# A change to a kernel

A Trainium2 kernel in Tile for eight cores. Each change is traced through the code before it is run; then its result is given, and at the end why.

## The inputs

From the reference program:

~~~python
D_MODEL = 1024
BATCH = 1
SEQ = 1024
DEPTH = 1
DN_HEADS = 8
DN_DK = 128
DN_DV = 128
DN_CONV = 4
DN_CHUNK = 64
DIL_GROUPS = ((128, 1), (512, 4), (2048, 16))
DIL_HEADS = 4
DIL_DH = 128
ATT_BLOCK = 128
NORM_EPS = 1e-6
N_DIL = len(DIL_GROUPS)
DN_QK_W = DN_HEADS * DN_DK
DN_V_W = DN_HEADS * DN_DV
DIL_W = DIL_HEADS * DIL_DH
PROJ_SIZES = (DN_QK_W, DN_QK_W, DN_V_W, DN_V_W, DN_HEADS, DN_HEADS,
              N_DIL * DIL_W, N_DIL * DIL_W, N_DIL * DIL_W, DIL_W, D_MODEL, D_MODEL)
PROJ_W = sum(PROJ_SIZES)
kernel_name = "hybrid_deltanet_dilated_alibi_block"
_drawn_inputs = setup_float32
def setup_float32(seed: int = 0) -> dict:
    key = jax.random.key(0)
    ks = jax.random.split(key, 12)
    f32 = jnp.float32
    x = jax.random.normal(ks[0], (BATCH, SEQ, D_MODEL), f32)
    norm_w = 1.0 + 0.01 * jax.random.normal(ks[1], (DEPTH, D_MODEL), f32)
    w_in = jax.random.normal(ks[2], (DEPTH, D_MODEL, PROJ_W), f32) * D_MODEL ** -0.5
    conv_w = jax.random.normal(ks[3], (DEPTH, DN_CONV, 2 * DN_QK_W + DN_V_W), f32) * DN_CONV ** -0.5
    a_log = jnp.log(jax.random.uniform(ks[4], (DEPTH, DN_HEADS), f32, 1.0, 16.0))
    dt = jnp.exp(jax.random.uniform(ks[5], (DEPTH, DN_HEADS), f32, np.log(1e-3), np.log(1e-1)))
    dt_bias = dt + jnp.log(-jnp.expm1(-dt))
    dn_norm_w = 1.0 + 0.01 * jax.random.normal(ks[6], (DEPTH, DN_DV), f32)
    w_o_dn = jax.random.normal(ks[7], (DEPTH, DN_V_W, D_MODEL), f32) * DN_V_W ** -0.5
    w_o_dil = jax.random.normal(ks[8], (DEPTH, DIL_W, D_MODEL), f32) * DIL_W ** -0.5
    w_out = jax.random.normal(ks[9], (DEPTH, D_MODEL, D_MODEL), f32) * D_MODEL ** -0.5
    final_norm_w = 1.0 + 0.01 * jax.random.normal(ks[10], (D_MODEL,), f32)
    return {"x": x, "norm_w": norm_w, "w_in": w_in, "conv_w": conv_w, "a_log": a_log,
            "dt_bias": dt_bias, "dn_norm_w": dn_norm_w, "w_o_dn": w_o_dn, "w_o_dil": w_o_dil,
            "w_out": w_out, "final_norm_w": final_norm_w}
def setup_float32(seed=0):
    import zlib
    import numpy as np
    out = dict(_drawn_inputs(seed))
    spreads = {}
    factors = {'norm_w': 8.0, 'dn_norm_w': 8.0, 'final_norm_w': 5.84}
    for name, (base, spread) in spreads.items():
        noise = np.random.default_rng([zlib.crc32(name.encode()), seed]).standard_normal(out[name].shape)
        drawn = base * np.exp(spread * noise) if base else spread * noise
        out[name] = __import__('jax').numpy.asarray(drawn.astype(out[name].dtype))
    for name, factor in factors.items():
        out[name] = (out[name] * factor).astype(out[name].dtype)
    return out
def setup_inputs():
    return {k: jnp.asarray(v).astype(jnp.bfloat16) for k, v in setup_float32(0).items()}
~~~

## The kernel

This version passes the check below. Parts that the changes do not touch are left out, as marked.

~~~python
import numpy as np
import concourse.bass as bass
from concourse import mybir
BF = mybir.dt.bfloat16
F32 = mybir.dt.float32
F16 = mybir.dt.float16
ACTF = mybir.ActivationFunctionType
ALU = mybir.AluOpType
AX = mybir.AxisListType
EPS = 1e-6
C_QA, C_KA, C_VA, C_ZA, C_BA = 0, 1024, 2048, 3072, 4096
C_QB, C_KB, C_VB, C_ZB, C_GA, C_GB = 4112, 5648, 7184, 8720, 9232, 10256
LEVELS = (2, 4, 8, 16, 32, 64)
def input_shard_spec():
    return {}
def _tables():
    import ml_dtypes
    bf = ml_dtypes.bfloat16
    t = np.arange(128)
    ident = np.eye(128, dtype=np.float32)
    minc = (t[:, None] <= t[None, :]).astype(np.float32)
    msx = (t[:, None] > t[None, :]).astype(np.float32)
# ... lines 23 to 29 stand in the diff
        i, j = t[:, None], t[None, :]
        lv.append(((i // (2 * b) == j // (2 * b)) & ((i // b) % 2 == 1) & ((j // b) % 2 == 0)).astype(np.uint16))
    masks = np.concatenate([lv[0]] + [m.T for m in lv[1:]], axis=1).astype(np.uint16)
    BIG = 1e30
    L = np.arange(128)
    d0 = np.zeros((2, 2, 128, 1152), np.float32)
    keys = (np.arange(8)[:, None] * 128 + tok[None, :]).reshape(-1)
    for par in range(2):
        for a in range(2):
            r = par + 2 * a
            dA = (r + 4 * L)[:, None] - keys[None, 0:512]
            dB = (r + 4 * L + 512)[:, None] - keys[None, 384:1024]
            d = np.concatenate([dA, dB], axis=1)
            d0[par, a] = np.where((d >= 0) & (d <= 128), d, BIG)
    def g1(lq, lk):
        d = lq[:, None] - lk[None, :]
        return np.where((d >= 0) & (d <= 128), d, BIG)
    def g2(lq, lk):
        d = lq[:, None] - lk[None, :]
        ok = (d >= 0) & (d % 4 == 0) & (d // 4 <= 128)
        return np.where(ok, d // 4, BIG)
    L2 = np.arange(256)
    d12 = np.concatenate([g1(L, L), g1(L + 128, L2), g2(L, L), g2(L + 128, L2)], axis=1)
    sl = 2.0 ** (-8.0 * np.arange(1, 13) / 12)
    dil = (1, 4, 16)
    slopes = np.zeros((8, 128, 3), np.float32)
    for p in range(8):
        for g in range(3):
            slopes[p, :, g] = -sl[g * 4 + p // 2] * dil[g]
    return sq, sqf, masks, d0.astype(bf), d12.astype(bf), slopes
def kernel(tc, ins, outs):
    nc = tc.nc
    x, w_in = ins["x"][0], ins["w_in"][0]
    out = outs[0][0]
    sq_np, sqf_np, mk_np, d0_np, d12_np, slopes_np = _tables()
    sq_d = nc.inline_tensor(sq_np, "c_sq")
    sqf_d = nc.inline_tensor(sqf_np, "c_sqf")
    mk_d = nc.inline_tensor(mk_np, "c_mk")
    d0_d = nc.inline_tensor(d0_np, "c_d0")
    d12_d = nc.inline_tensor(d12_np, "c_d12")
    sl_d = nc.inline_tensor(slopes_np, "c_sl")
    pid = nc.partition_id()
    hd = nc.snap(pid // 2)
    par = nc.snap(pid % 2)
    NL = 1 + len(LEVELS)
    import contextlib
    es = contextlib.ExitStack()
    with es:
        const = es.enter_context(tc.sbuf_pool(name="const", bufs=1))
# ... lines 79 to 86 stand in the diff
        def PB(shape, dt=F32):
            return psB.tile(shape, dt, name="pb", tag="pb")
# ... lines 89 to 95 stand in the diff
        def load_x(n):
            nc.sync.dma_start(out=xs[:, n, :], in_=x[n * 128:(n + 1) * 128, :])
        def load_cols(t, col):
            nc.sync.dma_start(out=t, in_=w_in.rearrange("(k p) c -> p k c", p=128)[:, :, col])
        dnww = big.tile([128, 4, 8, 128], BF, name="dnww", tag="dnw")
        wk_a, wv_a, wq_a, wz_a = (dnww[:, i] for i in range(4))
        wba = const.tile([128, 8, 16], BF, name="wba")
# ... lines 103 to 117 stand in the diff
        nc.scalar.dma_start(out=hp[:, 0:1], in_=ins["a_log"][0:1, bass.ds(pid, 1)].to_broadcast([128, 1]))
        nc.scalar.dma_start(out=hp[:, 1:2], in_=ins["dt_bias"][0:1, bass.ds(pid, 1)].to_broadcast([128, 1]))
        nc.sync.dma_start(out=sqf[:], in_=sqf_d[:, :])
        load_cols(wv_a, bass.ds(C_VA + pid * 128, 128))
        nc.sync.dma_start(out=mk[:], in_=mk_d[:, :])
        load_cols(wq_a, bass.ds(C_QA + pid * 128, 128))
        nc.scalar.dma_start(out=dnw[:], in_=ins["dn_norm_w"].rearrange("o c -> c o"))
        attw = big.tile([128, 10, 8, 128], BF, name="attw", tag="attw")
        for g in range(3):
            load_cols(attw[:, g], bass.ds(C_QB + g * 512 + hd * 128, 128))
            load_cols(attw[:, 3 + g], bass.ds(C_KB + g * 512 + hd * 128, 128))
            if g == 0:
                load_cols(wz_a, bass.ds(C_ZA + pid * 128, 128))
        for g in range(3):
            load_cols(attw[:, 6 + g], bass.ds(C_VB + g * 512 + hd * 128, 128))
        load_cols(attw[:, 9], bass.ds(C_ZB + hd * 128, 128))
        wqb, wkb, wvb, wzb = [attw[:, i] for i in range(3)], [attw[:, 3 + i] for i in range(3)], [attw[:, 6 + i] for i in range(3)], attw[:, 9]
        d0 = const.tile([128, 2, 1152], BF, name="d0")
        for a in range(2):
            nc.sync.dma_start(out=d0[:, a, :], in_=d0_d[bass.ds(par, 1), a].rearrange("o p f -> (o p) f"))
        d12 = const.tile([128, 768], BF, name="d12")
        nc.sync.dma_start(out=d12[:], in_=d12_d[:, :])
        slope = const.tile([128, 3], F32, name="slope")
        nc.sync.dma_start(out=slope[:], in_=sl_d[bass.ds(pid, 1)].rearrange("o p f -> (o p) f"))
        wg = [big.tile([128, 8, 1024], BF, name="wga", tag="xs"), big.tile([128, 8, 1024], BF, name="wgb", tag="wgb")]
        for i in range(2):
            for k in range(0, 8, 4):
                nc.sync.dma_start(out=wg[i][:, k:k + 4, :], in_=w_in[k * 128:(k + 4) * 128, C_GA + i * 1024:C_GA + i * 1024 + 1024].rearrange("(k p) c -> p k c", p=128))
        xo = big.tile([128, 1024], BF, name="xo")
        for c in range(4):
# ... lines 148 to 155 stand in the diff
        nc.gpsimd.memset(mh[:], -0.5)
        ones = const.tile([128, 128], BF, name="ones")
        nc.gpsimd.memset(ones[:], 1.0)
        onesf = const.tile([128, 128], F32, name="onesf")
        nc.gpsimd.memset(onesf[:], 1.0)
        id16 = const.tile([128, 128], F16, name="id16")
        nc.gpsimd.tensor_copy(out=id16[:], in_=ident)
        identb = ident.unsqueeze(1).to_broadcast([128, 4, 128])
        Tb = [big.tile([128, 4, 128], BF, name=f"Tb{hf}") for hf in range(2)]
        Qb = [[big.tile([128, 4, 128], BF, name=f"Qb{hf}_{i}") for i in range(NL - 1)] for hf in range(2)]
        def after(inst, prev):
            tc.add_manual_dep(inst.ins, prev.ins.name, mybir.DependencyInfo(mybir.DependencyClass.NoSync, mybir.DependencyReason.DATA), reason="order")
            return inst
        def rsqrt(dst, src, n):
            return nc.gpsimd.tensor_tensor(out=dst, in0=src, in1=mh[:, 0:n], op=ALU.pow)
        hT = big.tile([128, 8, 1024], F16, name="hT", tag="hT")
        nwf = const.tile([128, 8], F32, name="nwf")
        nc.gpsimd.tensor_copy(out=nwf[:], in_=nw[:])
        ev_i = 0
        for qr in range(4):
            dgs = []
            for n in (2 * qr, 2 * qr + 1):
                ss = sm.tile([128, 1], F32, name="ss")
                junk = wk.tile([128, 1024], BF, name="junk", tag="t2k")
                if n in (1, 3, 5):
                    nc.vector.scalar_tensor_tensor(out=junk[:], in0=xs[:, n, :], scalar=1.0, in1=xs[:, n, :], op0=ALU.mult, op1=ALU.mult, accum_out=ss[:])
                else:
                    nc.scalar.activation(junk[:], xs[:, n, :], ACTF.Square, accum_out=ss[:])
                rs = sm.tile([128, 1], F32, name="rs")
                nc.gpsimd.tensor_scalar(out=rs[:], in0=ss[:], scalar1=1.0 / 1024, scalar2=EPS, op0=ALU.mult, op1=ALU.add)
                last_rs = rsqrt(rs[:], rs[:], 1)
                dgn = sm.tile([128, 128], F16, name="dgn")
                nc.vector.tensor_scalar(out=dgn[:], in0=perm, scalar1=rs[:], scalar2=None, op0=ALU.mult)
                dgs.append(dgn)
            for j in range(4):
                pt = (PA if j % 2 == 0 else PB)([128, 2, 2, 128])
                for k2 in range(2):
                    for n2 in range(2):
                        nc.tensor.matmul(pt[:, k2, n2, :], xs[:, 2 * qr + n2, (2 * j + k2) * 128:(2 * j + k2 + 1) * 128], dgs[n2][:], start=True, stop=True)
                for k2 in range(2):
                    k = 2 * j + k2
                    o = hT[:, k, qr * 256:(qr + 1) * 256]
                    i_ = pt[:, k2].rearrange("p n c -> p (n c)")
                    if ev_i % 2:
                        nc.scalar.activation(o, i_, ACTF.Copy, scale=nwf[:, k:k + 1])
                    else:
                        last_ev = nc.vector.tensor_scalar(out=o, in0=i_, scalar1=nwf[:, k:k + 1], scalar2=None, op0=ALU.mult)
                    ev_i += 1
        wbas = const.tile([128, 8, 2], BF, name="wbas")
        nc.vector.tensor_copy(out=wbas[:], in_=wba[:].rearrange("p k (s h) -> p k s h", s=2)[:, :, :, bass.ds(pid, 1)].rearrange("p k s o -> p k (s o)"))
# ... lines 206 to 217 stand in the diff
                p = PA([128, 512])
# ... lines 219 to 224 stand in the diff
                for i in range(4):
                    o = 5 + i + hf * 512
                    nc.tensor.matmul(p[:], dg[:, idx * 4 + i, :], u[:, o:o + 512], start=(i == 0), stop=(i == 3))
                th = wk.tile([128, 512], BF, name="th")
# ... lines 229 to 235 stand in the diff
                nc.tensor.matmul(pba[:, n, :], hT[:, k, n * 128:(n + 1) * 128], wbas[:, k, :], start=(k == 0), stop=(k == 7))
        bap = const.tile([128, 16], F32, name="bap")
# ... lines 238 to 245 stand in the diff
        nc.vector.tensor_copy(out=hpf[:], in_=hp[:])
        beta = const.tile([128, 8], F32, name="beta")
        nc.scalar.activation(beta[:], ba[:, :, 0], ACTF.Tanh, scale=0.5)
        nc.vector.tensor_scalar(out=beta[:], in0=beta[:], scalar1=0.5, scalar2=0.5, op0=ALU.mult, op1=ALU.add)
        ea = const.tile([128, 1], F32, name="ea")
        nc.scalar.activation(ea[:], hpf[:, 0:1], ACTF.Exp)
        av = const.tile([128, 8], F32, name="av")
        nc.vector.tensor_scalar(out=av[:], in0=ba[:, :, 1], scalar1=hpf[:, 1:2], scalar2=None, op0=ALU.add)
        ab = const.tile([128, 8], F32, name="ab")
        nc.scalar.activation(ab[:], av[:], ACTF.Abs)
        nc.scalar.activation(ab[:], ab[:], ACTF.Exp, scale=-1.0)
        nc.scalar.activation(ab[:], ab[:], ACTF.Ln, bias=1.0)
        sp = const.tile([128, 8], F32, name="sp")
# ... lines 259 to 343 stand in the diff
            p = PB([128, 4, 128], BF)
            for c in range(4):
                nc.tensor.transpose(p[:, c, :], t[:, c, :], ident)
            u = wk.tile([128, 4, 128], BF, name=f"U{hf}")
            nc.scalar.copy(u[:], p[:])
            T[hf], U[hf] = t, u
        for i in range(1, NL):
            for hf in range(2):
                t, u = T[hf], U[hf]
                p = PB([128, 4, 128])
                for c in range(4):
                    nc.tensor.matmul(p[:, c, :], NN[:, hf * 4 + c, :], u[:, c, :], start=True, stop=True)
                q_ = Qb[hf][i - 1]
                nc.vector.copy_predicated(out=q_[:], mask=lvm[i], data=p[:])
                p = PB([128, 4, 128])
                for c in range(4):
                    nc.tensor.matmul(p[:, c, :], t[:, c, :], q_[:, c, :], start=True, stop=True)
                un = wk.tile([128, 4, 128], BF, name=f"U{hf}")
                nc.scalar.copy(un[:], p[:])
                if i < NL - 1:
                    p = PB([128, 4, 128])
                    for c in range(4):
                        nc.tensor.matmul(p[:, c, :], q_[:, c, :], t[:, c, :], start=True, stop=True)
                    tn = wk.tile([128, 4, 128], BF, name=f"T{hf}")
# ... lines 368 to 378 stand in the diff
            for k in range(8):
                nc.tensor.matmul(p[:], wz_a[:, k, :], hT[:, k, hf * 512:(hf + 1) * 512], start=(k == 0), stop=(k == 7))
            th = wk.tile([128, 512], BF, name="th")
            nc.scalar.activation(th[:], p[:], ACTF.Tanh, scale=0.5)
            nc.vector.scalar_tensor_tensor(out=zT[:, hf * 512:(hf + 1) * 512], in0=th[:], scalar=1.0, in1=p[:], op0=ALU.add, op1=ALU.mult)
# ... lines 384 to 428 stand in the diff
        tile_mesh_alltoall_device(tc, oaG[:], oaT[:], replica_groups=RG)
        hTp = big.tile([128, 8, 2, 256], F16, name="hTp")
        for k in range(8):
            nc.vector.tensor_copy(out=hTp[:, k].rearrange("p a (n l) -> p n a l", n=8), in_=hT[:, k].rearrange("p (n a q l) -> p q n a l", n=8, a=2, q=2)[:, bass.ds(par, 1)].rearrange("p q n a l -> p (q n) a l"))
        qb, kb, vv = [], [], []
        for g_ in range(3):
            p = PA([128, 512])
            for k in range(8):
                nc.tensor.matmul(p[:], wqb[g_][:, k, :], hTp[:, k].rearrange("p a l -> p (a l)"), start=(k == 0), stop=(k == 7))
# ... lines 438 to 456 stand in the diff
            p = PA([128, 4, 128])
            for c in range(4):
                n = hf * 4 + c
                for k in range(8):
                    nc.tensor.matmul(p[:, c, :], hT[:, k, n * 128:(n + 1) * 128], wvb[0][:, k, :], start=(k == 0), stop=(k == 7))
            nc.vector.tensor_copy(out=t[:, hf * 4:hf * 4 + 4, :], in_=p[:])
        vv.append(t)
        for g_ in (1, 2):
            p = PA([128, 4, 128])
            for c in range(4):
                for k in range(8):
                    nc.tensor.matmul(p[:, c, :], hTp[:, k, c // 2, (c % 2) * 128:(c % 2 + 1) * 128], wvb[g_][:, k, :], start=(k == 0), stop=(k == 7))
            t = big.tile([128, 4, 128], BF, name=f"vb{g_}")
            nc.vector.tensor_copy(out=t[:], in_=p[:])
            vv.append(t)
        zb = big.tile([128, 4, 128], BF, name="zb")
        p = PA([128, 4, 128])
        for c in range(4):
            for k in range(8):
                nc.tensor.matmul(p[:, c, :], hTp[:, k, c // 2, (c % 2) * 128:(c % 2 + 1) * 128], wzb[:, k, :], start=(k == 0), stop=(k == 7))
        th = wk.tile([128, 4, 128], BF, name="th")
        nc.scalar.activation(th[:], p[:], ACTF.Tanh, scale=0.5)
        nc.vector.scalar_tensor_tensor(out=zb[:], in0=th[:], scalar=1.0, in1=p[:], op0=ALU.add, op1=ALU.mult)
        obS = big.tile([128, 8, 2, 32], BF, name="obS")
        for a in range(2):
            for B in range(2):
                q0, q1, q2 = (qb[i][:, a, B * 128:(B + 1) * 128] for i in range(3))
                n0, nk = (512, 128) if B == 0 else (640, 256)
                W = n0 + 2 * nk
                ks = 0 if B == 0 else 384
                s = wk.tile([128, 1152], F32, name="s")
                pieces = [(q0, kb[0][:, ks:ks + 512], d0[:, a, B * 512:B * 512 + 512], 0, 512, 0)]
                if B:
                    pieces.append((q0, kb[0][:, ks + 512:ks + 640], d0[:, a, 1024:1152], 512, 128, 0))
                o1 = 0 if B == 0 else 128
                pieces.append((q1, kb[1][:, a, 0:nk], d12[:, o1:o1 + nk], n0, nk, 1))
                pieces.append((q2, kb[2][:, a, 0:nk], d12[:, 384 + o1:384 + o1 + nk], n0 + nk, nk, 2))
                for qq, kk, dd, off, wd, g_ in pieces:
                    p = PC([128, 512])
                    nc.tensor.matmul(p[:, 0:wd], qq, kk, start=True, stop=True)
                    nc.vector.scalar_tensor_tensor(out=s[:, off:off + wd], in0=dd, scalar=slope[:, g_:g_ + 1], in1=p[:, 0:wd], op0=ALU.mult, op1=ALU.add)
                nm = sm.tile([128, 1], F32, name="nm")
                nc.vector.tensor_reduce(out=nm[:], in_=s[:, 0:W], axis=AX.X, op=ALU.max, negate=True)
                pr = wk.tile([128, 1152], F16, name="pr", tag="hx")
                den = sm.tile([128, 1], F32, name="den")
                nc.scalar.activation(pr[:, 0:W], s[:, 0:W], ACTF.Exp, bias=nm[:], accum_out=den[:])
                rd = sm.tile([128, 1], F32, name="rd")
                nc.vector.reciprocal(rd[:], den[:])
                nb = W // 128
                pT = wk.tile([128, 9, 128], F16, name="pT", tag="t2k")
                for b0 in range(0, nb, 8):
                    b1 = min(nb, b0 + 8)
                    p = PC([128, 8, 128], F16)
# ... lines 510 to 513 left out
                for g_ in (1, 2):
                    vl += [vv[g_][:, a * 2 + i, :] for i in range(nk // 128)]
                po = PC([128, 128])
                for b in range(nb):
                    nc.tensor.matmul(po[:], pT[:, b, :], vl[b], start=(b == 0), stop=(b == nb - 1))
                ob = sm.tile([128, 128], BF, name="ob")
                nc.vector.scalar_tensor_tensor(out=ob[:], in0=po[:], scalar=rd[:], in1=zb[:, a * 2 + B, :], op0=ALU.mult, op1=ALU.mult)
                pt = PC([128, 128], BF)
                nc.tensor.transpose(pt[:], ob[:], ident)
                nc.scalar.activation(obS[:, 4 * B:4 * B + 4, a, :], pt[:].rearrange("p (s l) -> p s l", s=4), ACTF.Copy, scale=0.5)
# ... lines 524 to 529 left out
        wou = big.tile([128, 8, 1024], BF, name="wou", tag="hT")
        nc.sync.dma_start(out=wou[:], in_=ins["w_out"][0].rearrange("(k p) c -> p k c", p=128))
        hTo = big.tile([128, 8, 128], F16, name="hTo")
        nc.vector.tensor_copy(out=hTo[:], in_=hT[:, :, bass.ds(pid * 128, 128)])
        tg = big.tile([128, 16, 128], BF, name="tg", tag="tg")
        for q4 in range(4):
            p = PA([128, 4, 128])
# ... lines 537 to 540 left out
            nc.scalar.activation(tg[:, q4 * 4:q4 * 4 + 4, :], p[:], ACTF.Tanh, scale=0.5)
        mT = big.tile([128, 8, 128], BF, name="mT", tag="s_q")
        for q2_ in range(2):
            pa_ = PA([128, 4, 128])
            pb_ = PA([128, 4, 128])
# ... lines 546 to 554 left out
            sl = slice(q2_ * 4, q2_ * 4 + 4)
            m1 = wk.tile([128, 4, 128], F32, name="m1", tag="s")
            nc.vector.scalar_tensor_tensor(out=m1[:], in0=tg[:, 8 + q2_ * 4:12 + q2_ * 4, :], scalar=1.0, in1=pb_[:], op0=ALU.add, op1=ALU.mult)
            m2 = wk.tile([128, 4, 128], F32, name="m2", tag="s")
            nc.vector.scalar_tensor_tensor(out=m2[:], in0=tg[:, sl, :], scalar=1.0, in1=pa_[:], op0=ALU.add, op1=ALU.mult)
            nc.vector.tensor_tensor(out=mT[:, sl, :], in0=m1[:], in1=m2[:], op=ALU.add)
        xr = wk.tile([128, 1024], F32, name="xr", tag="s")
        ssx = const.tile([128, 2], F32, name="ssx")
        for hf in range(2):
            p = PA([128, 512])
            for k in range(8):
                nc.tensor.matmul(p[:], mT[:, k, :], wou[:, k, hf * 512:(hf + 1) * 512], start=(k == 0), stop=(k == 7))
            nc.vector.scalar_tensor_tensor(out=xr[:, hf * 512:(hf + 1) * 512], in0=p[:], scalar=0.5, in1=xo[:, hf * 512:(hf + 1) * 512], op0=ALU.mult, op1=ALU.add)
            junk = wk.tile([128, 1024], BF, name="junk", tag="t2k")
            nc.scalar.activation(junk[:, 0:512], xr[:, hf * 512:(hf + 1) * 512], ACTF.Square, accum_out=ssx[:, hf:hf + 1])
        mx = sm.tile([128, 1], F32, name="mx")
        nc.vector.tensor_tensor(out=mx[:], in0=ssx[:, 0:1], in1=ssx[:, 1:2], op=ALU.add)
        nc.vector.tensor_scalar(out=mx[:], in0=mx[:], scalar1=1.0 / 1024, scalar2=EPS, op0=ALU.mult, op1=ALU.add)
        rx = sm.tile([128, 1], F32, name="rx")
        rsqrt(rx[:], mx[:], 1)
        y = big.tile([128, 1024], BF, name="y", tag="hTo")
        nc.vector.scalar_tensor_tensor(out=y[:], in0=xr[:], scalar=rx[:], in1=fnw[:], op0=ALU.mult, op1=ALU.mult)
        ev = big.tile([128, 8, 1024], BF, name="ev", tag="wgb")
        tile_mesh_allgather_device(tc, ev[:], y[:], "R p f -> S p R f", replica_groups=RG)
        for c in range(4):
            nc.sync.dma_start(out=out.rearrange("(r l c) f -> c l r f", l=32, c=4)[c], in_=ev[c * 32:(c + 1) * 32])
~~~

## The check

Each version is built for the chip and then run in the instruction-level simulator with its race detector on. The run must end, and the outputs must be finite and agree with the reference within bounds. A version can fail by a data race, a semaphore race, a deadlock, NaN or inf, wrong values, a read of memory that it has not written, or a refusal by the build. The simulator fills memory that was never written with NaN and refuses most reads of bytes that still belong to an earlier tile. Tile gives a tile its slot at its first write; tiles of one tag take their slots in the order in which the code first writes them, while other ready work may be reordered; a deadlock over slots is found when the kernel is built.

## Change 1, to the kernel above

~~~diff
--- before.py
+++ after.py
@@ -23,7 +23,7 @@
     tok = np.array([4 * l + c for c in range(4) for l in range(32)])
     perm = np.zeros((128, 128), np.float32)
     perm[tok, t] = 1.0
-    sq = np.concatenate([ident, minc, msx, perm, np.tile(-1e30 * msx, (1, 4))], axis=1).astype(bf)
+    sq = np.concatenate([perm, ident, minc, msx, -1e30 * msx], axis=1).astype(bf)
     sqf = np.concatenate([minc, perm.T], axis=1).astype(np.float32)
     lv = []
     for b in (1,) + LEVELS:
@@ -79,8 +79,8 @@
         big = es.enter_context(tc.sbuf_pool(name="big", bufs=1))
         wk = es.enter_context(tc.sbuf_pool(name="wk", bufs=2))
         sm = es.enter_context(tc.sbuf_pool(name="sm", bufs=3))
-        psA = es.enter_context(tc.psum_pool(name="psA", bufs=3))
-        psB = es.enter_context(tc.psum_pool(name="psB", bufs=3))
+        psA = es.enter_context(tc.psum_pool(name="psA", bufs=2))
+        psB = es.enter_context(tc.psum_pool(name="psB", bufs=4))
         psC = es.enter_context(tc.psum_pool(name="psC", bufs=2))
         def PA(shape, dt=F32):
             return psA.tile(shape, dt, name="pa", tag="pa")
@@ -89,7 +89,7 @@
         def PC(shape, dt=F32):
             return psC.tile(shape, dt, name="pc", tag="pc")
         xs = big.tile([128, 8, 1024], BF, name="xs", tag="xs")
-        sq = const.tile([128, 1024], BF, name="sq")
+        sq = const.tile([128, 640], BF, name="sq")
         sqf = const.tile([128, 256], F32, name="sqf")
         mk = const.tile([128, NL * 128], mybir.dt.uint16, name="mk")
         nw = const.tile([128, 8], BF, name="nw")
@@ -103,15 +103,19 @@
         cw = const.tile([128, 3, 4], BF, name="cw")
         hp = const.tile([128, 2], BF, name="hp")
         dnw = const.tile([128, 1], BF, name="dnw_")
+        warm = const.tile([128, 1], F32, name="warm")
+        nc.vector.memset(warm[:], 0.0)
+        nc.scalar.activation(warm[:], warm[:], ACTF.Exp)
         load_x(0)
-        nc.sync.dma_start(out=sq[:], in_=sq_d[:, :])
+        nc.sync.dma_start(out=sq[:, 0:128], in_=sq_d[:, 0:128])
         load_x(1)
         nc.scalar.dma_start(out=nw[:], in_=ins["norm_w"][0].rearrange("(k p) -> p k", p=128))
         for n in range(2, 6):
             load_x(n)
+        load_x(6)
         load_cols(wk_a, bass.ds(C_KA + pid * 128, 128))
-        load_x(6)
         load_x(7)
+        nc.sync.dma_start(out=sq[:, 128:640], in_=sq_d[:, 128:640])
         load_cols(wba[:], slice(C_BA, C_BA + 16))
         for i in (1, 2, 0):
             nc.scalar.dma_start(out=cw[:, i, :], in_=ins["conv_w"][0].rearrange("j c -> c j")[bass.ds(pid * 128 + i * 1024, 128), :])
@@ -148,8 +152,8 @@
             nc.sync.dma_start(out=xo[c * 32:(c + 1) * 32, :], in_=x.rearrange("(s l c) f -> s c l f", c=4, l=32)[bass.ds(pid, 1), c].rearrange("s l f -> (s l) f"))
         fnw = const.tile([128, 1024], BF, name="fnw")
         nc.sync.dma_start(out=fnw[:], in_=ins["final_norm_w"][:].unsqueeze(0).to_broadcast([128, 1024]))
-        negm = sq[:, 512:1024]
-        ident, minc, msx, perm = (sq[:, i * 128:(i + 1) * 128] for i in range(4))
+        perm, ident, minc, msx, negm = (sq[:, i * 128:(i + 1) * 128] for i in range(5))
+        negm = negm.unsqueeze(1).to_broadcast([128, 4, 128])
         mincf, permTf = sqf[:, 0:128], sqf[:, 128:256]
         lvm = [mk[:, i * 128:(i + 1) * 128].unsqueeze(1).to_broadcast([128, 4, 128]) for i in range(NL)]
         mh = const.tile([128, 16], F32, name="mh")
@@ -206,12 +210,14 @@
         cwf = const.tile([128, 3, 4], F32, name="cwf")
         nc.gpsimd.tensor_scalar(out=cwf[:], in0=cw[:], scalar1=0.5, scalar2=None, op0=ALU.mult)
         dg = const.tile([128, 12, 128], BF, name="dg")
-        for i in (4, 5, 6, 7, 8, 9, 10, 11, 0, 1, 2, 3):
+        for i in (4, 5, 6, 7):
+            nc.vector.tensor_scalar(out=dg[:, i, :], in0=ident, scalar1=cwf[:, i // 4, i % 4:i % 4 + 1], scalar2=None, op0=ALU.mult)
+        for i in (8, 9, 10, 11, 0, 1, 2, 3):
             after(nc.gpsimd.tensor_scalar(out=dg[:, i, :], in0=ident, scalar1=cwf[:, i // 4, i % 4:i % 4 + 1], scalar2=None, op0=ALU.mult), last_rs)
         for hf in range(2):
             for t_ in [Tb[hf]] + Qb[hf]:
                 after(nc.gpsimd.tensor_copy(out=t_[:], in_=identb), last_rs)
-        def proj_conv(w, idx, name):
+        def proj(w, name):
             u = wk.tile([128, 1032], BF, name="u", tag="u")
             nc.gpsimd.memset(u[:, 0:8], 0.0)
             for hf in range(2):
@@ -219,6 +225,8 @@
                 for k in range(8):
                     nc.tensor.matmul(p[:], w[:, k, :], hT[:, k, hf * 512:(hf + 1) * 512], start=(k == 0), stop=(k == 7))
                 nc.scalar.copy(u[:, 8 + hf * 512:520 + hf * 512].rearrange("p (n l c) -> p n l c", n=4, c=4), p[:].rearrange("p (n c l) -> p n l c", n=4, c=4))
+            return u
+        def conv(u, idx, name):
             s = big.tile([128, 1024], BF, name=f"s_{name}")
             for hf in range(2):
                 p = PA([128, 512])
@@ -229,7 +237,14 @@
                 nc.scalar.activation(th[:], p[:], ACTF.Tanh)
                 nc.vector.scalar_tensor_tensor(out=s[:, hf * 512:(hf + 1) * 512], in0=th[:], scalar=1.0, in1=p[:], op0=ALU.add, op1=ALU.mult)
             return s
-        kT = proj_conv(wk_a, 1, "k")
+        def sumsq(s):
+            s2 = wk.tile([128, 1024], BF, name="s2", tag="hx")
+            nc.scalar.activation(s2[:], s[:], ACTF.Square)
+            p = PB([128, 8])
+            for n in range(8):
+                nc.tensor.matmul(p[:, n:n + 1], s2[:, n * 128:(n + 1) * 128], ones[:, 0:1], start=True, stop=True)
+            return p
+        uk = proj(wk_a, "k")
         pba = PB([128, 8, 2])
         for n in range(8):
             for k in range(8):
@@ -238,8 +253,7 @@
         nc.vector.tensor_copy(out=bap[:], in_=pba[:].rearrange("p n s -> p (n s)"))
         pba = PB([128, 8, 2])
         nc.tensor.matmul(pba[:].rearrange("p n s -> p (n s)"), permTf, bap[:], start=True, stop=True)
-        vT = proj_conv(wv_a, 2, "v")
-        qT = proj_conv(wq_a, 0, "q")
+        kT = conv(uk, 1, "k")
         ba = const.tile([128, 8, 2], F32, name="ba")
         nc.vector.tensor_copy(out=ba[:], in_=pba[:])
         hpf = const.tile([128, 2], F32, name="hpf")
@@ -259,85 +273,37 @@
         nc.vector.scalar_tensor_tensor(out=sp[:], in0=av[:], scalar=0.0, in1=ab[:], op0=ALU.max, op1=ALU.add)
         g = const.tile([128, 8], F32, name="g")
         nc.vector.tensor_scalar(out=g[:], in0=sp[:], scalar1=ea[:], scalar2=-1.0, op0=ALU.mult, op1=ALU.mult)
-        pg = PB([128, 16])
-        nc.tensor.matmul(pg[:, 0:8], mincf, g[:], start=True, stop=True)
-        nc.tensor.matmul(pg[:, 8:16], onesf[:], g[:], start=True, stop=True)
-        gcl = const.tile([128, 16], F32, name="gcl")
-        nc.vector.tensor_copy(out=gcl[:], in_=pg[:])
-        ee = const.tile([128, 24], F32, name="ee")
-        nc.scalar.activation(ee[:, 0:16], gcl[:], ACTF.Exp)
-        gd = const.tile([128, 8], F32, name="gd")
-        nc.vector.tensor_tensor(out=gd[:], in0=gcl[:, 8:16], in1=gcl[:, 0:8], op=ALU.subtract)
-        nc.scalar.activation(ee[:, 16:24], gd[:], ACTF.Exp)
-        mg = big.tile([128, 8, 128], BF, name="mg")
-        msg = big.tile([128, 8, 128], BF, name="msg")
         gb = const.tile([128, 8], BF, name="gb")
         nc.vector.tensor_copy(out=gb[:], in_=g[:])
         gbb = gb[:].unsqueeze(2).to_broadcast([128, 8, 128])
-        nc.vector.tensor_tensor(out=mg[:], in0=minc.unsqueeze(1).to_broadcast([128, 8, 128]), in1=gbb, op=ALU.mult)
+        msg = big.tile([128, 8, 128], BF, name="msg")
         nc.vector.tensor_tensor(out=msg[:], in0=msx.unsqueeze(1).to_broadcast([128, 8, 128]), in1=gbb, op=ALU.mult)
         gam = big.tile([128, 8, 128], BF, name="gam")
-        gamT = big.tile([128, 8, 128], BF, name="gamT")
-        eg = big.tile([128, 8, 128], BF, name="eg")
         for hf in range(2):
             sl = slice(hf * 4, hf * 4 + 4)
-            for dst, lh, rh in ((gam, minc, msg), (gamT, msx, mg), (eg, ones[:], mg)):
-                p = PB([128, 4, 128])
-                nc.tensor.matmul(p[:], lh, rh[:, sl, :], start=True, stop=(dst is not gamT))
-                if dst is gamT:
-                    nc.tensor.matmul(p[:], ident, negm, start=False, stop=True)
-                nc.scalar.activation(dst[:, sl, :], p[:], ACTF.Exp)
-        ssq = PB([128, 16])
-        for i, s in enumerate((kT, qT)):
-            s2 = wk.tile([128, 1024], BF, name="s2", tag="hx")
-            nc.scalar.activation(s2[:], s[:], ACTF.Square)
-            for n in range(8):
-                nc.tensor.matmul(ssq[:, i * 8 + n:i * 8 + n + 1], s2[:, n * 128:(n + 1) * 128], ones[:, 0:1], start=True, stop=True)
-        ssf = const.tile([128, 16], F32, name="ssf")
-        nc.vector.tensor_scalar(out=ssf[:], in0=ssq[:], scalar1=EPS, scalar2=None, op0=ALU.add)
+            p = PB([128, 4, 128])
+            nc.tensor.matmul(p[:], minc, msg[:, sl, :], start=True, stop=True)
+            nc.scalar.activation(gam[:, sl, :], p[:], ACTF.Exp)
+        pk2 = sumsq(kT)
+        ssk = const.tile([128, 8], F32, name="ssk")
+        nc.vector.tensor_scalar(out=ssk[:], in0=pk2[:], scalar1=EPS, scalar2=None, op0=ALU.add)
         rk = const.tile([128, 8], F32, name="rk")
-        rsqrt(rk[:], ssf[:, 0:8], 8)
-        qe = const.tile([128, 8], F32, name="qe")
-        nc.vector.tensor_scalar(out=qe[:], in0=ssf[:, 8:16], scalar1=EPS * 128, scalar2=None, op0=ALU.mult)
+        rsqrt(rk[:], ssk[:], 8)
         br = const.tile([128, 8], F32, name="br")
         nc.vector.tensor_tensor(out=br[:], in0=beta[:], in1=rk[:], op=ALU.mult)
         cc_ = const.tile([128, 8], F32, name="cc_")
         nc.vector.scalar_tensor_tensor(out=cc_[:], in0=br[:], scalar=-1.0, in1=rk[:], op0=ALU.mult, op1=ALU.mult)
-        ce = const.tile([128, 8], F32, name="ce")
-        nc.vector.tensor_tensor(out=ce[:], in0=cc_[:], in1=ee[:, 0:8], op=ALU.mult)
-        qdT = big.tile([128, 1024], BF, name="qdT")
-        nc.vector.tensor_tensor(out=qdT[:], in0=qT[:], in1=eg[:].rearrange("p n t -> p (n t)"), op=ALU.mult)
-        vb = big.tile([128, 8, 128], BF, name="vb", tag="msg")
-        kw = big.tile([128, 8, 128], BF, name="kw", tag="mg")
-        kd = big.tile([128, 8, 128], BF, name="kd")
-        pk = PB([128, 8, 128], BF)
-        for n in range(8):
-            nc.tensor.transpose(pk[:, n, :], kT[:, n * 128:(n + 1) * 128], ident)
-        nc.vector.tensor_tensor(out=kw[:], in0=pk[:], in1=ce[:].unsqueeze(2).to_broadcast([128, 8, 128]), op=ALU.mult)
-        nc.vector.tensor_tensor(out=kd[:], in0=pk[:], in1=ee[:, 16:24].unsqueeze(2).to_broadcast([128, 8, 128]), op=ALU.mult)
-        pv = PB([128, 8, 128], BF)
-        for n in range(8):
-            nc.tensor.transpose(pv[:, n, :], vT[:, n * 128:(n + 1) * 128], ident)
-        nc.vector.tensor_tensor(out=vb[:], in0=pv[:], in1=br[:].unsqueeze(2).to_broadcast([128, 8, 128]), op=ALU.mult)
         NN = big.tile([128, 8, 128], BF, name="NN")
-        aq = big.tile([128, 8, 128], BF, name="aq")
-        for hf in range(2):
-            p = PB([128, 4, 128])
-            p2 = PB([128, 4, 128])
-            for c in range(4):
-                n = hf * 4 + c
-                ts = slice(n * 128, (n + 1) * 128)
+        U = [None, None]
+        T = [None, None]
+        for hf in range(2):
+            p = PB([128, 4, 128])
+            for c in range(4):
+                ts = slice((hf * 4 + c) * 128, (hf * 4 + c + 1) * 128)
                 nc.tensor.matmul(p[:, c, :], kT[:, ts], kT[:, ts], start=True, stop=True)
-                nc.tensor.matmul(p2[:, c, :], kT[:, ts], qT[:, ts], start=True, stop=True)
             for c in range(4):
                 n = hf * 4 + c
                 nc.vector.scalar_tensor_tensor(out=NN[:, n, :], in0=p[:, c, :], scalar=cc_[:, n:n + 1], in1=gam[:, n, :], op0=ALU.mult, op1=ALU.mult)
-            sl = slice(hf * 4, hf * 4 + 4)
-            nc.vector.tensor_tensor(out=aq[:, sl, :], in0=p2[:], in1=gamT[:, sl, :], op=ALU.mult)
-        U = [None, None]
-        T = [None, None]
-        wT = big.tile([128, 8, 128], BF, name="wT", tag="gam")
-        for hf in range(2):
             sl = slice(hf * 4, hf * 4 + 4)
             t = Tb[hf]
             nc.vector.copy_predicated(out=t[:], mask=lvm[0], data=NN[:, sl, :])
@@ -368,11 +334,99 @@
                     (nc.vector.tensor_copy if hf else nc.scalar.copy)(tn[:], p[:])
                     T[hf] = tn
                 U[hf] = un
+        pg = PB([128, 16])
+        nc.tensor.matmul(pg[:, 0:8], mincf, g[:], start=True, stop=True)
+        nc.tensor.matmul(pg[:, 8:16], onesf[:], g[:], start=True, stop=True)
+        gcl = const.tile([128, 16], F32, name="gcl")
+        nc.vector.tensor_copy(out=gcl[:], in_=pg[:])
+        ee = const.tile([128, 24], F32, name="ee")
+        nc.scalar.activation(ee[:, 0:16], gcl[:], ACTF.Exp)
+        gd = const.tile([128, 8], F32, name="gd")
+        nc.vector.tensor_tensor(out=gd[:], in0=gcl[:, 8:16], in1=gcl[:, 0:8], op=ALU.subtract)
+        nc.scalar.activation(ee[:, 16:24], gd[:], ACTF.Exp)
+        ce = const.tile([128, 8], F32, name="ce")
+        nc.vector.tensor_tensor(out=ce[:], in0=cc_[:], in1=ee[:, 0:8], op=ALU.mult)
+        kw = big.tile([128, 8, 128], BF, name="kw")
+        kd = big.tile([128, 8, 128], BF, name="kd")
+        pk = PB([128, 8, 128], BF)
+        for n in range(8):
+            nc.tensor.transpose(pk[:, n, :], kT[:, n * 128:(n + 1) * 128], ident)
+        nc.vector.tensor_tensor(out=kw[:], in0=pk[:], in1=ce[:].unsqueeze(2).to_broadcast([128, 8, 128]), op=ALU.mult)
+        nc.vector.tensor_tensor(out=kd[:], in0=pk[:], in1=ee[:, 16:24].unsqueeze(2).to_broadcast([128, 8, 128]), op=ALU.mult)
+        vT = conv(proj(wv_a, "v"), 2, "v")
+        vb = big.tile([128, 8, 128], BF, name="vb", tag="msg")
+        pv = PB([128, 8, 128], BF)
+        for n in range(8):
+            nc.tensor.transpose(pv[:, n, :], vT[:, n * 128:(n + 1) * 128], ident)
+        nc.vector.tensor_tensor(out=vb[:], in0=pv[:], in1=br[:].unsqueeze(2).to_broadcast([128, 8, 128]), op=ALU.mult)
+        wT = big.tile([128, 8, 128], BF, name="wT", tag="gam")
+        uu, mx_ = [], []
+        for hf in range(2):
+            wn = big.tile([128, 4, 128], BF, name=f"wn{hf}", tag=f"Qb{hf}_0")
+            p = PB([128, 4, 128])
+            for c in range(4):
+                nc.tensor.matmul(p[:, c, :], U[hf][:, c, :], kw[:, hf * 4 + c, :], start=True, stop=True)
+            nc.scalar.copy(wn[:], p[:])
+            u_ = big.tile([128, 4, 128], BF, name=f"uu{hf}", tag=f"Qb{hf}_2")
+            p = PB([128, 4, 128])
+            for c in range(4):
+                nc.tensor.matmul(p[:, c, :], U[hf][:, c, :], vb[:, hf * 4 + c, :], start=True, stop=True)
+            nc.vector.tensor_copy(out=u_[:], in_=p[:])
+            uu.append(u_)
+            m_ = big.tile([128, 4, 128], BF, name=f"mx{hf}", tag=f"Qb{hf}_1")
+            p = PB([128, 4, 128])
+            for c in range(4):
+                nc.tensor.matmul(p[:, c, :], wn[:, c, :], kd[:, hf * 4 + c, :], start=True, stop=True)
+            nc.scalar.copy(m_[:], p[:])
+            mx_.append(m_)
         for hf in range(2):
             p = PB([128, 4, 128])
             for c in range(4):
                 nc.tensor.matmul(p[:, c, :], kw[:, hf * 4 + c, :], U[hf][:, c, :], start=True, stop=True)
             nc.scalar.copy(wT[:, hf * 4:hf * 4 + 4, :], p[:])
+        Sb = [big.tile([128, 4, 128], BF, name=f"Sb{hf}", tag=f"Qb{hf}_3") for hf in range(2)]
+        S32 = None
+        for n in range(7):
+            pS = PB([128, 128])
+            nc.tensor.matmul(pS[:], kd[:, n, :], uu[n // 4][:, n % 4, :], start=True, stop=(n == 0))
+            S_n = Sb[(n + 1) // 4][:, (n + 1) % 4, :]
+            S32_n = wk.tile([128, 128], F32, name="S32")
+            if n == 0:
+                nc.vector.tensor_copy(out=S_n, in_=pS[:])
+                nc.vector.tensor_copy(out=S32_n[:], in_=pS[:])
+            else:
+                nc.tensor.matmul(pS[:], mx_[n // 4][:, n % 4, :], Sb[n // 4][:, n % 4, :], start=False, stop=True)
+                nc.vector.scalar_tensor_tensor(out=S_n, in0=S32[:], scalar=ee[:, 8 + n:9 + n], in1=pS[:], op0=ALU.mult, op1=ALU.add)
+                if n < 6:
+                    nc.vector.scalar_tensor_tensor(out=S32_n[:], in0=S32[:], scalar=ee[:, 8 + n:9 + n], in1=pS[:], op0=ALU.mult, op1=ALU.add)
+            S32 = S32_n
+        mg = big.tile([128, 8, 128], BF, name="mg")
+        nc.vector.tensor_tensor(out=mg[:], in0=minc.unsqueeze(1).to_broadcast([128, 8, 128]), in1=gbb, op=ALU.mult)
+        gamT = big.tile([128, 8, 128], BF, name="gamT")
+        eg = big.tile([128, 8, 128], BF, name="eg")
+        for hf in range(2):
+            sl = slice(hf * 4, hf * 4 + 4)
+            p = PB([128, 4, 128])
+            nc.tensor.matmul(p[:], msx, mg[:, sl, :], start=True, stop=False)
+            nc.tensor.matmul(p[:], ident, negm, start=False, stop=True)
+            nc.scalar.activation(gamT[:, sl, :], p[:], ACTF.Exp)
+            p = PB([128, 4, 128])
+            nc.tensor.matmul(p[:], ones[:], mg[:, sl, :], start=True, stop=True)
+            nc.scalar.activation(eg[:, sl, :], p[:], ACTF.Exp)
+        qT = conv(proj(wq_a, "q"), 0, "q")
+        pq2 = sumsq(qT)
+        qe = const.tile([128, 8], F32, name="qe")
+        nc.vector.tensor_scalar(out=qe[:], in0=pq2[:], scalar1=EPS, scalar2=EPS * 128, op0=ALU.add, op1=ALU.mult)
+        qdT = big.tile([128, 1024], BF, name="qdT")
+        nc.vector.tensor_tensor(out=qdT[:], in0=qT[:], in1=eg[:].rearrange("p n t -> p (n t)"), op=ALU.mult)
+        aq = big.tile([128, 8, 128], BF, name="aq")
+        for hf in range(2):
+            p2 = PB([128, 4, 128])
+            for c in range(4):
+                ts = slice((hf * 4 + c) * 128, (hf * 4 + c + 1) * 128)
+                nc.tensor.matmul(p2[:, c, :], kT[:, ts], qT[:, ts], start=True, stop=True)
+            sl = slice(hf * 4, hf * 4 + 4)
+            nc.vector.tensor_tensor(out=aq[:, sl, :], in0=p2[:], in1=gamT[:, sl, :], op=ALU.mult)
         zT = big.tile([128, 1024], BF, name="zT")
         for hf in range(2):
             p = PA([128, 512])
@@ -384,45 +438,35 @@
         dnwf = const.tile([128, 1], F32, name="dnwf")
         nc.vector.tensor_scalar(out=dnwf[:], in0=dnw[:], scalar1=0.5, scalar2=None, op0=ALU.mult)
         oaT = big.tile([128, 8, 128], BF, name="oaT", tag="eg")
-        S32 = S = None
-        for n in range(8):
-            hf, c = n // 4, n % 4
-            pvn = PB([128, 128])
-            nc.tensor.matmul(pvn[:], U[hf][:, c, :], vb[:, n, :], start=True, stop=(n == 0))
-            if n > 0:
-                nc.tensor.matmul(pvn[:], wT[:, n, :], S[:], start=False, stop=True)
-            vn = wk.tile([128, 128], BF, name="vn")
-            nc.vector.tensor_copy(out=vn[:], in_=pvn[:])
-            if n < 7:
-                pS = PB([128, 128])
-                nc.tensor.matmul(pS[:], kd[:, n, :], vn[:], start=True, stop=True)
-                S_n = wk.tile([128, 128], BF, name="S")
-                S32_n = wk.tile([128, 128], F32, name="S32")
-                if n == 0:
-                    nc.vector.tensor_copy(out=S_n[:], in_=pS[:])
-                    nc.vector.tensor_copy(out=S32_n[:], in_=pS[:])
-                else:
-                    nc.vector.scalar_tensor_tensor(out=S_n[:], in0=S32[:], scalar=ee[:, 8 + n:9 + n], in1=pS[:], op0=ALU.mult, op1=ALU.add)
-                    nc.vector.scalar_tensor_tensor(out=S32_n[:], in0=S32[:], scalar=ee[:, 8 + n:9 + n], in1=pS[:], op0=ALU.mult, op1=ALU.add)
-            po = PB([128, 128])
-            if n > 0:
-                nc.tensor.matmul(po[:], qdT[:, n * 128:(n + 1) * 128], S[:], start=True, stop=False)
-            nc.tensor.matmul(po[:], aq[:, n, :], vn[:], start=(n == 0), stop=True)
-            if n < 7:
-                S, S32 = S_n, S32_n
-            junk2 = sm.tile([128, 128], BF, name="junk2")
-            so = sm.tile([128, 1], F32, name="so")
-            nc.scalar.activation(junk2[:], po[:], ACTF.Square, accum_out=so[:])
-            mo = sm.tile([128, 1], F32, name="mo")
-            nc.vector.tensor_scalar(out=mo[:], in0=so[:], scalar1=1.0 / 128, scalar2=qe[:, n:n + 1], op0=ALU.mult, op1=ALU.add)
-            ro = sm.tile([128, 1], F32, name="ro")
-            rsqrt(ro[:], mo[:], 1)
-            og = sm.tile([128, 128], BF, name="og")
-            nc.scalar.activation(og[:], po[:], ACTF.Copy, scale=ro[:])
-            pt = PB([128, 128], BF)
-            nc.tensor.transpose(pt[:], og[:], ident)
-            nc.vector.scalar_tensor_tensor(out=oaT[:, n, :].rearrange("p (c l) -> p c l", c=4), in0=pt[:].rearrange("p (l c) -> p c l", c=4), scalar=dnwf[:],
-                                           in1=zT[:, n * 128:(n + 1) * 128].rearrange("p (c l) -> p c l", c=4), op0=ALU.mult, op1=ALU.mult)
+        for hf in range(2):
+            sl = slice(hf * 4, hf * 4 + 4)
+            c0 = 1 - hf
+            pvn = PB([128, 4, 128])
+            for c in range(c0, 4):
+                nc.tensor.matmul(pvn[:, c, :], wT[:, hf * 4 + c, :], Sb[hf][:, c, :], start=True, stop=True)
+            vn = big.tile([128, 4, 128], BF, name=f"vn{hf}", tag=f"Qb{hf}_4")
+            nc.vector.tensor_tensor(out=vn[:, c0:4, :], in0=pvn[:, c0:4, :], in1=uu[hf][:, c0:4, :], op=ALU.add)
+            po = PB([128, 4, 128])
+            for c in range(4):
+                n = hf * 4 + c
+                if n > 0:
+                    nc.tensor.matmul(po[:, c, :], qdT[:, n * 128:(n + 1) * 128], Sb[hf][:, c, :], start=True, stop=False)
+                nc.tensor.matmul(po[:, c, :], aq[:, n, :], (vn if n else uu[0])[:, c, :], start=(n == 0), stop=True)
+            junk2 = wk.tile([128, 4, 128], BF, name="junk2", tag="th")
+            nc.scalar.activation(junk2[:], po[:], ACTF.Square)
+            so = sm.tile([128, 4], F32, name="so")
+            nc.vector.tensor_reduce(out=so[:], in_=junk2[:], axis=AX.X, op=ALU.add)
+            mo = sm.tile([128, 4], F32, name="mo")
+            nc.vector.scalar_tensor_tensor(out=mo[:], in0=so[:], scalar=1.0 / 128, in1=qe[:, sl], op0=ALU.mult, op1=ALU.add)
+            ro = sm.tile([128, 4], F32, name="ro")
+            rsqrt(ro[:], mo[:], 4)
+            og = wk.tile([128, 4, 128], BF, name="og", tag="th")
+            nc.vector.tensor_tensor(out=og[:], in0=po[:], in1=ro[:].unsqueeze(2).to_broadcast([128, 4, 128]), op=ALU.mult)
+            pt = PB([128, 4, 128], BF)
+            for c in range(4):
+                nc.tensor.transpose(pt[:, c, :], og[:, c, :], ident)
+            nc.vector.scalar_tensor_tensor(out=oaT[:, sl, :].rearrange("p n (c l) -> p n c l", c=4), in0=pt[:].rearrange("p n (l c) -> p n c l", c=4), scalar=dnwf[:],
+                                           in1=zT[:, hf * 512:(hf + 1) * 512].rearrange("p (n c l) -> p n c l", n=4, c=4), op0=ALU.mult, op1=ALU.mult)
         oaG = big.tile([128, 8, 128], BF, name="oaG", tag="s_k")
         from concourse.kernels.custom_comms.mesh import tile_mesh_alltoall_device, tile_mesh_allgather_device
         RG = [list(range(8))]
@@ -438,19 +482,19 @@
             t = big.tile([128, 2, 256], F16, name=f"qb{g_}")
             nc.scalar.activation(t[:].rearrange("p a l -> p (a l)"), p[:], ACTF.Copy, scale=128 ** -0.5)
             qb.append(t)
-        t = big.tile([128, 1024], F16, name="kb0", tag="s_v")
-        for hf in range(2):
-            p = PA([128, 512])
-            for k in range(8):
-                nc.tensor.matmul(p[:], wkb[0][:, k, :], hT[:, k, hf * 512:(hf + 1) * 512], start=(k == 0), stop=(k == 7))
-            nc.vector.tensor_copy(out=t[:, hf * 512:(hf + 1) * 512], in_=p[:])
-        kb.append(t)
-        for g_ in (1, 2):
-            p = PA([128, 512])
-            for k in range(8):
-                nc.tensor.matmul(p[:], wkb[g_][:, k, :], hTp[:, k].rearrange("p a l -> p (a l)"), start=(k == 0), stop=(k == 7))
-            t = big.tile([128, 2, 256], F16, name=f"kb{g_}")
-            nc.vector.tensor_copy(out=t[:].rearrange("p a l -> p (a l)"), in_=p[:])
+            if g_ == 0:
+                t = big.tile([128, 1024], F16, name="kb0", tag="s_v")
+                for hf in range(2):
+                    p = PA([128, 512])
+                    for k in range(8):
+                        nc.tensor.matmul(p[:], wkb[0][:, k, :], hT[:, k, hf * 512:(hf + 1) * 512], start=(k == 0), stop=(k == 7))
+                    nc.scalar.copy(t[:, hf * 512:(hf + 1) * 512], p[:])
+            else:
+                p = PA([128, 512])
+                for k in range(8):
+                    nc.tensor.matmul(p[:], wkb[g_][:, k, :], hTp[:, k].rearrange("p a l -> p (a l)"), start=(k == 0), stop=(k == 7))
+                t = big.tile([128, 2, 256], F16, name=f"kb{g_}")
+                nc.scalar.copy(t[:].rearrange("p a l -> p (a l)"), p[:])
             kb.append(t)
         t = big.tile([128, 8, 128], BF, name="vb0")
         for hf in range(2):
~~~

### Trace

1. The diff in order.
 - `sq` shrinks from 1024 to 640 columns: perm, ident, minc, msx, then one `-1e30 * msx` block.
 - psA goes from 3 to 2 bufs, psB from 3 to 4; psC stays at 2.
 - A `warm` tile is added, `sq` is loaded by two DMAs, and x loads are reordered.
 - `negm` becomes a broadcast of one block.
 - dg 4..7 move to VectorE.
 - `proj_conv` splits into `proj` (tag u) and `conv`; `sumsq` is added (tag hx, one PB).
 - The k path and the inversion come first, with the decay, v and q paths after.
 - `kw` loses tag mg. New tiles `wn`, `mx`, `uu`, `Sb`, `vn` use tags Qb{hf}_0, 1, 2, 3, 4.
 - The state recurrence gets its own loop; the output is computed per half, with `junk2` and `og` on tag th.
 - kb projections interleave with qb and are evicted by ScalarE.

2. Table layout. Five 128-column blocks give 640, matching `sq` at [128, 640]. The unpacking `perm, ident, minc, msx, negm` follows the concatenation. DMA one writes 0:128 (perm) and DMA two writes 128:640. Are ident, minc, msx and negm covered? They are columns 128:256, 256:384, 384:512 and 512:640, all inside DMA two, and Tile tracks the write-to-read edge. The old negm was `np.tile(..., (1, 4))`, so a step-0 broadcast over 4 supplies the same values as a moving operand: 4 x 128 = 512 columns, the limit of one matmul. Consistent.

3. PSUM count. 2 + 4 + 2 = 8 slots, and each tile is at most 2 KiB: `pk` is 8 x 128 x 2 B = 2048 B. It fits the 8 banks of the Trainium skill's page "PSUM — Partial Sum Buffer".

4. Are two PA slots enough? `proj` opens one p, copies it out, then opens the next. `conv` opens p, reads it by tanh and the vector op, then the next. The later merge loop holds `pa_` and `pb_` together, which is exactly two, and both are released by the m1/m2 reads before the next trip. No third is needed at once.

5. Startup. `warm` is memset by VectorE and read by ScalarE in place; nothing else reads it. `wga` (tag xs) waits for the xs readers, which need perm and x. Both come earlier on the sync queue than wga's DMA, so no cycle forms. The dg 4..7 writes use `ident` and `cwf`, both in SBUF at partition 0, legal on VectorE.

6. k path. `uk = proj`, then two small pba tiles, `kT = conv(uk, 1)`. `gb` and `msg` are written before the gam matmul; `gam` before `NN`; `ssk` from `pk2`, then `rk`, `br`, `cc_` before the first `scalar=cc_[:, n:n + 1]`. `beta` comes from unchanged lines above. `U` and `T` are set before the loop uses them. Tb and Qb were filled with identity earlier. All producers precede their readers.

7. Tag reuse. Qb{hf}_0 to 5 exist since NL - 1 = 6.
 - `wn` takes Qb_0, last read at i=1; `mx` takes Qb_1 (i=2); `uu` takes Qb_2 (i=3); `Sb` takes Qb_3 (i=4); `vn` takes Qb_4 (i=5).
 - Every new tile is first written after data that depends on the final U or later, so the old readers do not depend on it.
 - `vb` on msg waits for the gam matmuls; `wT` on gam waits for NN; `oaT` on eg waits for `qdT`; `kb0` on s_v waits for the v transposes; `oaG` on s_k waits for aq. All are earlier in code, with no cycle.
 - The final U tiles stay live until their last reads, the `wT` matmuls.

8. Is the new recurrence algebraically the old one? Old: pvn = U^T vb + wT^T S with wT = kw^T U, so vn = U^T vb + U^T kw S, and pS = kd^T vn. New: `uu` = U^T vb, `wn` = U^T kw, `mx` = wn^T kd. Used as stationary, mx gives mx^T S = kd^T wn S. Then pS = kd^T uu + kd^T wn S. No operand is transposed wrongly.

9. Recurrence indices.
 - n=0: pS = kd0^T uu0, start and stop both true; writes Sb[0] column 1 and S32.
 - n=3: reads Sb[0] column 3 and mx[0] column 3, writes Sb[1] column 0.
 - n=6: reads Sb[1] column 2, writes Sb[1] column 3.
 The scalar is `ee[:, 8 + n]`, the exp of the chunk total, as before. Sb[0] column 0 is never written. Is it read? The loop reads it only for n >= 1, and the output loop starts at c0 = 1 for hf=0 and skips the qdT product at n=0. Not read.

10. At n=6 `S32_n` is allocated and never written. Tile assigns a slot at first write, so it takes none; nothing reads it after the loop. For n=1..5, S32 of trip n-2 was last read at trip n-1, so two slots suffice.

11. `pvn` and `vn`. For hf=0 only columns 1:4 are written, and `pvn[:, c0:4, :]` with `vn[:, c0:4, :]` touches just those. At n=0 `(vn if n else uu[0])[:, c, :]` takes uu[0] column 0, correct for zero state. For hf=1 c0 = 0 and all four are used. Closed.

12. `po` holds four groups in one bank. Each `start=True` clears the bits of the whole bank, per the same skill page. Could the qdT matmul of c=2 (needing only Sb) go before the aq matmul of c=1 (needing vn)? Then c=1 would lose its first product. In code order each pair completes before the next start: c=0 single, c=1 start then add, c=2 start then add. Tile tracks PSUM dependencies by bank and leaves two TensorE instructions of one tensor in queue order, so a disjoint column does not free them to swap. The skill page also states that matmuls complete in program order. This remains the most delicate access, and that order closes it.

13. Output operands. `so` [128,4] is the fp32 reduce of junk2 [128,4,128]; `mo` = so/128 + qe[:, sl], with qe = (ss + EPS) * 128 EPS, equal to the old form. `rsqrt(..., 4)` uses mh[:, 0:4] in SBUF, so GpSimd touches no PSUM. `og` has one PSUM input. The final op has three free dims (n, c, l), zT in SBUF and pt in PSUM. Tag th has two slots of 1024 B, and junk2 and og fit.

14. Precision. uu, wn and mx are now rounded to bf16; S32 still carries the fp32 state. Extra rounding of a few parts per thousand is added to a chain that already rounded vn and S. Squares rounded to bf16 average over 128 terms. The check's bound is not printed, so a small doubt stays.

15. Space, per partition: kw +2048, sq -768, vn and S -1024, sm junk2 and og -1536, plus a few tiny tiles. The net is negative.

16. kb loop: g_=0 builds kb0 from hT, g_=1,2 from hTp; one `kb.append(t)` per trip after `qb.append(t)` keeps indices 0..2. ScalarE copying fp32 PSUM to F16 SBUF is legal.

17. Weighing: no fault is found on any traced schedule. The riskiest access is the pair of matmuls per column in `po`, closed by bank-level tracking and queue order; the added bf16 roundings are second. The version is forecast to pass.

Verdict before the run: it passes the check (chance of passing: 86 in 100).

### Result

The version was refused by the build.

~~~text
AssertionError: scalar_tensor_tensor: in0 lowers to [[512, 128], [128, 4], [1, 4], [4, 32]], which has 3 free dimensions of more than one element; the compiler back end takes at most two besides the partition dimension (contiguous dimensions merge: slice or rearrange the operand so that they do, or issue one scalar_tensor_tensor per outer index) (the compiler back end: "ScalarTensorTensor instruction requires 2D or 3D inputs")
~~~

## Trying a fix

The message names `in0` of a `scalar_tensor_tensor` with steps and counts `[128, 4], [1, 4], [4, 32]` after the partition pair `[512, 128]`. That is `pt`, [128, 4, 128], viewed as "p n (l c) -> p n c l": n steps 128, c steps 1 and l steps 4. No neighbouring pair merges, so three free dimensions remain where two are allowed. The change caused it by batching the final `oaT` write over a half; the old line handled one chunk and had only c and l. Step 13 counted the three dimensions without a limit. The `oaT` and `zT` views are contiguous and merge, so only `pt` offends. The repair issues one instruction per outer index n. No other printed `scalar_tensor_tensor` has three unmerged free dimensions; the similar view in `proj` belongs to `nc.scalar.copy` and was there before.

~~~diff
--- before.py
+++ after.py
@@ -466,6 +466,8 @@
             for c in range(4):
                 nc.tensor.transpose(pt[:, c, :], og[:, c, :], ident)
-            nc.vector.scalar_tensor_tensor(out=oaT[:, sl, :].rearrange("p n (c l) -> p n c l", c=4), in0=pt[:].rearrange("p n (l c) -> p n c l", c=4), scalar=dnwf[:],
-                                           in1=zT[:, hf * 512:(hf + 1) * 512].rearrange("p (n c l) -> p n c l", n=4, c=4), op0=ALU.mult, op1=ALU.mult)
+            for c in range(4):
+                n = hf * 4 + c
+                nc.vector.scalar_tensor_tensor(out=oaT[:, n, :].rearrange("p (c l) -> p c l", c=4), in0=pt[:, c, :].rearrange("p (l c) -> p c l", c=4), scalar=dnwf[:],
+                                               in1=zT[:, n * 128:(n + 1) * 128].rearrange("p (c l) -> p c l", c=4), op0=ALU.mult, op1=ALU.mult)
         oaG = big.tile([128, 8, 128], BF, name="oaG", tag="s_k")
         from concourse.kernels.custom_comms.mesh import tile_mesh_alltoall_device, tile_mesh_allgather_device
~~~

Each `in0` now has the free pairs [1, 4] and [4, 32], two dimensions, the form the kernel used before. The four instructions cover all of `oaT[:, sl, :]` with the same element mapping. No tile or byte is added, and `pt` stays live until its fourth read, with four PB slots. What weighs against it is a fault that the refusal hid: the build stopped here, so the later kb loop, the slot reuse and the added bf16 roundings are still unchecked. Chance of passing: 86 in 100.

The patched version passed the check.

The run confirms that the build accepts the per-chunk form and that the rest of the change holds in the simulator; the patched version was not run on a chip. The patch cures the fault. It gives up only the batching of the last `scalar_tensor_tensor`: eight instructions over both halves instead of two, with the same element mapping. The other batched operations of the output loop stay, and no other printed line needs mending.

## Why change 1 failed

The deciding rule comes from the message: a `scalar_tensor_tensor` operand may keep at most two free dimensions once contiguous ones have merged. Two dimensions of more than one element merge only where the outer step equals the inner step times the inner count. The kernel before the change was protected because it issued the same reorder once per chunk, as `"p (l c) -> p c l"`, so the chunk index was a Python loop variable and not a dimension of the operand.

On a chip. The build refuses this version, so no program exists and nothing reaches a chip.

The trace in hindsight. Step 13 went wrong. It wrote "The final op has three free dims (n, c, l), zT in SBUF and pt in PSUM" and raised no objection, having weighed the memories but not how many free dimensions the instruction takes.

The printed code showed the growth: the removed line permuted one chunk, and the new line adds n in front of the same permutation. Lowering the three operands by hand separates them: `oaT` and `zT` collapse to one run of 512, whereas `pt` does not.

Step 17's "no fault is found on any traced schedule" missed it because the fault lies in an operand's shape and not in a schedule. The slot counts in steps 3 and 4 and the recurrence in steps 8 and 9 recount correctly. The `po` groups that the trace called riskiest stand unchanged in the patched version, which passed.

To carry over. When a per-chunk `scalar_tensor_tensor` is batched by adding an outer index, lower each operand to step and count, merge what is contiguous, and check that at most two free dimensions of more than one element remain; a permuted view that already used both for one chunk fits for four only if the added dimension merges with its neighbour.
